# A change to a kernel

A Trainium2 kernel in Tile. Each change is traced through the code before it is run; then its result is given, and at the end why.

## The inputs

From the reference program:

~~~python
D_MODEL = 2048
BATCH = 1
SEQ = 256
DEPTH = 1
N_META = 16
GDN_HEADS = 16
GDN_DK = 128
GDN_DV = 128
CONV_K = 4
CHUNK = 64
FOX_HEADS = 16
FOX_DH = 128
Q_BLOCK = 128
D_FF = 4 * D_MODEL
NORM_EPS = 1e-6
GDN_QK = GDN_HEADS * GDN_DK
GDN_V = GDN_HEADS * GDN_DV
GDN_CONV_DIM = 2 * GDN_QK + GDN_V
FOX_W = FOX_HEADS * FOX_DH
IN_SPLITS = (GDN_CONV_DIM, GDN_V, GDN_HEADS, GDN_HEADS, 3 * FOX_W, FOX_HEADS, D_MODEL, D_MODEL)
N_IN = sum(IN_SPLITS)
IN_SPLIT_IDX = tuple(int(i) for i in np.cumsum(IN_SPLITS)[:-1])
kernel_name = "gdn_fox_gated_hybrid_block"
_drawn_inputs = setup_inputs
def setup_inputs(seed: int = 0) -> dict:
    key = jax.random.key(seed)
    ks = jax.random.split(key, 20)
    f32 = jnp.float32
    nrm = lambda k, shape, scale: jax.random.normal(k, shape, f32) * scale
    gain = lambda k, shape: 1.0 + 0.02 * jax.random.normal(k, shape, f32)
    x = nrm(ks[0], (BATCH, SEQ, D_MODEL), 1.0)
    meta_tokens = nrm(ks[1], (N_META, D_MODEL), 1.0)
    mix_norm_g = gain(ks[2], (DEPTH, D_MODEL))
    w_in = nrm(ks[3], (DEPTH, D_MODEL, N_IN), D_MODEL ** -0.5)
    conv_w = nrm(ks[4], (DEPTH, CONV_K, GDN_CONV_DIM), CONV_K ** -0.5)
    a_log = jnp.log(jax.random.uniform(ks[5], (DEPTH, GDN_HEADS), f32, 1.0, 16.0))
    dt = jnp.exp(jax.random.uniform(ks[6], (DEPTH, GDN_HEADS), f32, math.log(1e-3), math.log(1e-1)))
    dt_bias = dt + jnp.log(-jnp.expm1(-dt))
    gdn_norm_g = gain(ks[7], (DEPTH, GDN_DV))
    w_o_gdn = nrm(ks[8], (DEPTH, GDN_V, D_MODEL), GDN_V ** -0.5)
    fox_q_norm_g = gain(ks[9], (DEPTH, FOX_DH))
    fox_k_norm_g = gain(ks[10], (DEPTH, FOX_DH))
    fox_f_bias = jax.random.uniform(ks[11], (DEPTH, FOX_HEADS), f32, 3.0, 6.0)
    w_o_fox = nrm(ks[12], (DEPTH, FOX_W, D_MODEL), FOX_W ** -0.5)
    w_out = nrm(ks[13], (DEPTH, D_MODEL, D_MODEL), D_MODEL ** -0.5)
    mlp_norm_g = gain(ks[14], (DEPTH, D_MODEL))
    w_up = nrm(ks[15], (DEPTH, D_MODEL, D_FF), D_MODEL ** -0.5)
    w_down = nrm(ks[16], (DEPTH, D_FF, D_MODEL), D_FF ** -0.5)
    final_norm_g = gain(ks[17], (D_MODEL,))
    return {"x": x, "meta_tokens": meta_tokens, "mix_norm_g": mix_norm_g, "w_in": w_in,
            "conv_w": conv_w, "a_log": a_log, "dt_bias": dt_bias, "gdn_norm_g": gdn_norm_g,
            "w_o_gdn": w_o_gdn, "fox_q_norm_g": fox_q_norm_g, "fox_k_norm_g": fox_k_norm_g,
            "fox_f_bias": fox_f_bias, "w_o_fox": w_o_fox, "w_out": w_out, "mlp_norm_g": mlp_norm_g,
            "w_up": w_up, "w_down": w_down, "final_norm_g": final_norm_g}
def setup_inputs(seed=0):
    import zlib
    import numpy as np
    out = dict(_drawn_inputs(seed))
    spreads = {}
    factors = {'mix_norm_g': 4.657,
     'gdn_norm_g': 8.0,
     'fox_q_norm_g': 8.0,
     'fox_k_norm_g': 8.0,
     'mlp_norm_g': 12.695,
     'final_norm_g': 7.906}
    for name, (base, spread) in spreads.items():
        noise = np.random.default_rng([zlib.crc32(name.encode()), seed]).standard_normal(out[name].shape)
        drawn = base * np.exp(spread * noise) if base else spread * noise
        out[name] = __import__('jax').numpy.asarray(drawn.astype(out[name].dtype))
    for name, factor in factors.items():
        out[name] = (out[name] * factor).astype(out[name].dtype)
    return out
~~~

## The kernel

This version passes the check below. Parts that the changes do not touch are left out, as marked.

~~~python
from contextlib import ExitStack
import concourse.bass as bass
import concourse.tile as tile
from concourse import mybir
from concourse.masks import make_identity
from concourse._compat import with_exitstack
F32 = mybir.dt.float32
F32R = mybir.dt.float32r
BF16 = mybir.dt.bfloat16
AF = mybir.ActivationFunctionType
ALU = mybir.AluOpType
AX = mybir.AxisListType
P = 128
D = 2048
KT = D // P
NM = 16
T = NM + 256
H = 16
DFF = 4 * D
EPS = 1e-6
NEG = -1e30
LAST = 8
TMP_BUFS = {"t128": 10, "t272": 10, "t512": 4}
C_Q, C_K, C_V, C_Z = 0, 2048, 4096, 6144
C_B, C_FQ, C_FK, C_FV, C_F = 8192, 8224, 10272, 12320, 14368
C_GA, C_GB = 14384, 16432
@with_exitstack
def hybrid_block(ctx: ExitStack, tc: tile.TileContext, x, meta_tokens, mix_norm_g, w_in, conv_w, a_log,
# ... lines 29 to 31 left out
    xf = x.rearrange("b s d -> (b s) d")
    outf = out.rearrange("b s d -> (b s) d")
    win = w_in.rearrange("l k n -> (l k) n")
    wog = w_o_gdn.rearrange("l k n -> (l k) n")
    wof = w_o_fox.rearrange("l k n -> (l k) n")
# ... lines 37 to 39 left out
    const = ctx.enter_context(tc.tile_pool(name="const", bufs=1))
    big = ctx.enter_context(tc.tile_pool(name="big", bufs=6))
    heads = ctx.enter_context(tc.tile_pool(name="heads", bufs=16))
    tmp = ctx.enter_context(tc.tile_pool(name="tmp", bufs=1, reuse_waits="tile"))
    wraw = ctx.enter_context(tc.tile_pool(name="wraw", bufs=3))
    wspl = ctx.enter_context(tc.tile_pool(name="wspl", bufs=3))
    dram = ctx.enter_context(tc.tile_pool(name="dram", bufs=1, space=bass.MemoryType.DRAM))
    psA = ctx.enter_context(tc.tile_pool(name="psA", bufs=4, space=bass.MemoryType.PSUM))
    psS = ctx.enter_context(tc.tile_pool(name="psS", bufs=4, space=bass.MemoryType.PSUM))
    def tt(shape, name, dtype=F32):
        n = 1
        for d in shape[1:]:
            n *= d
        for size, tag in ((128, "t128"), (272, "t272"), (512, "t512")):
            if n <= size:
                return tmp.tile(shape, dtype, name=name, tag=tag, bufs=TMP_BUFS[tag])
        raise ValueError(n)
    def big_tile(shape, name, dtype=F32):
        return big.tile(shape, dtype, name=name, tag="big")
    def head_tile(name, dtype=F32):
        return heads.tile([P, 256], dtype, name=name, tag="head")
    def ps_tile():
        return psS.tile([P, 512], F32, name="ps", tag="ps")
    def acc_tile():
        return psA.tile([P, 512], F32, name="acc", tag="acc")
    act, dve, pe, pool = nc.scalar, nc.vector, nc.tensor, nc.gpsimd
    def acopy(out, in_, scale=1.0):
        act.activation(out=out, in_=in_, func=AF.Copy, scale=scale)
    def f(ap):
        return ap.bitcast(F32)
    tasks = []
    done = set()
    def pump():
        for g in list(tasks):
            try:
                next(g)
            except StopIteration:
                tasks.remove(g)
    def drain():
        while tasks:
            pump()
    def until(*names):
        while not all(n in done for n in names):
            yield
    def pause(n):
        for _ in range(n):
            yield
    def split(raw, nk, ncol):
        wh = wspl.tile([P, nk, ncol], F32R, name="wh", tag="wh")
        wl = wspl.tile([P, nk, ncol], F32R, name="wl", tag="wl")
        with tc.high_priority():
            acopy(wh, raw)
            dve.tensor_tensor(out=wl, in0=raw, in1=f(wh), op=ALU.subtract)
        return wh, wl
    ahead = []
    def load(wv, c0, ncol, k, per):
        raw = wraw.tile([P, per, ncol], F32, name="raw", tag="raw")
        nc.sync.dma_start(out=raw, in_=wv[:, k:k + per, c0:c0 + ncol])
        return raw
    def stream(w, c0, ncol, nkt, k0=0):
        per = 2048 // ncol
        wv = w.rearrange("(kt p) n -> p kt n", p=P)
        for a in range(0, nkt, per):
            half = per // 2
            cuts = (0, half, per)
            if ahead:
                raw = ahead.pop(0)
                if len(ahead):
                    cuts = (0, 2, 4, per)
            else:
                raw = load(wv, c0, ncol, k0 + a, per)
            for b, e in zip(cuts, cuts[1:]):
                wh, wl = split(raw[:, b:e, :], e - b, ncol)
                for i in range(e - b):
                    yield a + b + i, wh[:, i, :], wl[:, i, :]
    def part(m, kt, i, n0, n1):
        return m[kt // 8][:, kt % 8, i, n0:n1]
    def gemm_ws(w, c0, m, n0, n1):
        n = n1 - n0
        accs = [acc_tile(), acc_tile()]
        for kt, wh, wl in stream(w, c0, 256, KT):
            for c in range(2):
                s = slice(c * P, (c + 1) * P)
                o = accs[c][:, 0:n]
                if n <= 256:
                    pe.matmul(accs[c][:, 0:2 * n].rearrange("p (a n) -> p a n", a=2), wh[:, s],
                              m[kt // 8][:, kt % 8, :, n0:n1], start=(kt == 0), stop=False)
                else:
                    pe.matmul(o, wh[:, s], part(m, kt, 0, n0, n1), start=(kt == 0), stop=False)
                    pe.matmul(o, wh[:, s], part(m, kt, 1, n0, n1), start=False, stop=False)
                pe.matmul(o, wl[:, s], part(m, kt, 0, n0, n1), start=False, stop=(kt == KT - 1))
            pump()
        return accs
    def sum_parts(dst, acc):
        acopy(dst, acc[:, 256:512])
        dve.tensor_tensor(out=dst, in0=acc[:, 0:256], in1=dst, op=ALU.add)
    def gemm_ts(w, c0, lh, ll, nkt, k0=0, last=0, finish=None):
        accs = [acc_tile(), acc_tile()]
        def step(kt, wh, wl, t):
            a, b = lh(kt, t), ll(kt, t)
            pe.matmul(accs[t], a, wh, start=(kt == 0), stop=False)
            pe.matmul(accs[t], a, wl, start=False, stop=False)
            pe.matmul(accs[t], b, wh, start=False, stop=(kt == nkt - 1 - (last if t else 0)))
        for kt, wh, wl in stream(w, c0, 512, nkt, k0):
            for t in range(1 if kt >= nkt - last else 2):
                step(kt, wh, wl, t)
            pump()
        if last:
            finish(0, accs[0], 0, 512)
            finish(1, accs[1], 0, 512)
            for c in (0, 256):
                o = acc_tile()[:, 0:256]
                for kt, wh, wl in stream(w, c0 + c, 256, last, k0 + nkt - last):
                    a, b = lh(kt + nkt - last, 1), ll(kt + nkt - last, 1)
                    pe.matmul(o, a, wh, start=(kt == 0), stop=False)
                    pe.matmul(o, a, wl, start=False, stop=False)
                    pe.matmul(o, b, wh, start=False, stop=(kt == last - 1))
                finish(1, o, c, c + 256)
        return accs
    rs = const.tile([P, 3], F32, name="rs")
    dve.memset(rs, 1.0)
    nh = const.tile([P, 48], F32, name="nh")
    dve.memset(nh, -0.5)
    ph = const.tile([P, 48], F32, name="ph")
    dve.memset(ph, 0.5)
    ones = const.tile([P, P], F32, name="ones")
    dve.memset(ones, 1.0)
    ident = const.tile([P, P], F32, name="ident")
    make_identity(nc, ident)
    pa = tt([16, P], "pa")
    X = big_tile([P, 2, D], "X")
    Xm = big_tile([NM, D], "Xm")
    pb = tt([19, P], "pb")
    with tc.high_priority():
# ... lines 174 to 177 left out
        acopy(tt([P, 3], "wt"), rs)
        wv = win.rearrange("(kt p) n -> p kt n", p=P)
        xv = xf.rearrange("(t p) n -> p t n", p=P)
        for a, b in ((0, 2), (2, 4), (4, 8), (8, 12), (12, 16)):
            nc.sync.dma_start(out=X[:, :, a * P:b * P], in_=xv[:, :, a * P:b * P])
            if a == 0:
                nc.sync.dma_start(out=Xm, in_=meta_tokens)
            if a % 8 == 0:
                ahead.append(wraw.tile([P, 8, 256], F32, name="raw", tag="raw"))
            (nc.scalar if a < 8 else nc.sync).dma_start(out=ahead[-1][:, a % 8:a % 8 + b - a, :],
                                                        in_=wv[:, a:b, C_K:C_K + 256])
        nc.scalar.dma_start(out=pb[0:16], in_=mlp_norm_g.rearrange("l (a p) -> (l a) p", p=P))
        nc.scalar.dma_start(out=pb[16:17], in_=gdn_norm_g)
        nc.scalar.dma_start(out=pb[17:18], in_=fox_q_norm_g)
        nc.scalar.dma_start(out=pb[18:19], in_=fox_k_norm_g)
    ut = const.tile([P, P], F32, name="ut")
    pool.affine_select(out=ut, in_=ones, compare_op=ALU.is_ge, fill=0.0, base=0,
                       pattern=[[1, P]], channel_multiplier=-1)
    identb = const.tile([P, P], BF16, name="identb")
    dve.tensor_copy(out=identb, in_=ident)
    mask_up = const.tile([P, P], F32, name="mask_up")
    dve.tensor_scalar(out=mask_up, in0=ut, scalar1=-1.0, scalar2=-NEG, op0=ALU.add, op1=ALU.mult)
    maskb = const.tile([P, P], BF16, name="maskb")
# ... lines 201 to 203 left out
    def powc(out, in_, e):
        pool.tensor_tensor(out=out, in0=in_, in1=e, op=ALU.pow)
    pT = const.tile([P, 35], F32, name="pT")
    gqk = const.tile([P, 1], F32, name="gqk")
    ps = acc_tile()
    pe.transpose(out=ps[:, 0:16], in_=pa, identity=ident[:16, :16])
    dve.tensor_copy(out=pT[:, 0:16], in_=ps[:, 0:16])
    rp = const.tile([P, 3, 4], F32, name="rp")
    dve.memset(rp, 1.0)
    es = const.tile([P, 3], F32, name="es")
    RU = const.tile([P, T], F32, name="RU")
    def token_row(dst, cols):
        ps = ps_tile()
        n = 0
        for c, r in cols:
            rb = tt([P, P], "rb")
            dve.tensor_scalar(out=rb[:r], in0=ones[:r], scalar1=c, scalar2=None, op0=ALU.mult)
            pe.transpose(out=ps[:, n:n + r], in_=rb[:r], identity=ident[:r, :r])
            n += r
        acopy(dst, ps[:, 0:n])
    def row_scales():
        yield from pause(4)
        for i in range(4):
            q = slice(i * 512, (i + 1) * 512)
            act.activation(out=tt([NM, 512], "sq"), in_=Xm[:, q], func=AF.Square, accum_out=rp[:NM, 0, i:i + 1])
            act.activation(out=tt([P, 512], "sq"), in_=X[:, 0, q], func=AF.Square, accum_out=rp[:, 1, i:i + 1])
            dve.scalar_tensor_tensor(out=tt([P, 512], "sq"), in0=X[:, 1, q], scalar=1.0, in1=X[:, 1, q],
                                     op0=ALU.mult, op1=ALU.mult, accum_out=rp[:, 2, i:i + 1])
            yield
        dve.tensor_reduce(out=rs, in_=rp, axis=AX.X, op=ALU.add)
        dve.tensor_scalar(out=rs, in0=rs, scalar1=1.0 / D, scalar2=EPS, op0=ALU.mult, op1=ALU.add)
        dve.tensor_scalar(out=es, in0=rs, scalar1=EPS, scalar2=None, op0=ALU.mult)
        powc(rs, rs, nh[:, 0:3])
        yield
        token_row(RU, [(rs[:NM, 0:1], NM), (rs[:, 1:2], P), (rs[:, 2:3], P)])
        ps = ps_tile()
        pe.transpose(out=ps[:, 0:19], in_=pb, identity=ident[:19, :19])
        dve.tensor_copy(out=pT[:, 16:35], in_=ps[:, 0:19])
        dve.tensor_tensor(out=gqk, in0=pT[:, 33:34], in1=pT[:, 34:35], op=ALU.mult)
    u = [big_tile([P, 8, 2, T], f"u{i}", F32R) for i in range(2)]
    def prepare_u():
        for kt in range(KT):
            s = slice(kt * P, (kt + 1) * P)
            ps = ps_tile()
            pe.transpose(out=ps[:, 0:NM], in_=Xm[:, s], identity=ident[:NM, :NM])
            for t in range(2):
                pe.transpose(out=ps[:, NM + t * P:NM + (t + 1) * P], in_=X[:, t, s], identity=ident)
            g = pT[:, kt:kt + 1]
            with tc.high_priority():
                acopy(part(u, kt, 0, 0, T), ps[:, 0:T], scale=g)
                dve.scalar_tensor_tensor(out=part(u, kt, 1, 0, T), in0=ps[:, 0:T], scalar=g,
                                         in1=f(part(u, kt, 0, 0, T)), op0=ALU.mult, op1=ALU.subtract)
            yield
    tasks.append(prepare_u())
    for _ in range(2):
        pump()
    tasks.append(row_scales())
    cwT = const.tile([P, 4, 48], F32, name="cwT")
    bc = const.tile([P, 3, H], F32, name="bc")
    sm = const
    def small_columns():
        rawS = wraw.tile([P, KT, 48], F32, name="rawS", tag="raw")
        wv = win.rearrange("(kt p) n -> p kt n", p=P)
        nc.sync.dma_start(out=rawS[:, :, 0:32], in_=wv[:, :, C_B:C_B + 32])
        nc.sync.dma_start(out=rawS[:, :, 32:48], in_=wv[:, :, C_F:C_F + 16])
        pc = [tt([96, P], f"pc{i}") for i in range(2)]
        cwv = conv_w.rearrange("l t (c p) -> (l t c) p", p=P)
        for i in range(2):
            nc.sync.dma_start(out=pc[i], in_=cwv[i * 96:(i + 1) * 96, :])
        nc.sync.dma_start(out=bc[:, 0, :], in_=a_log.partition_broadcast(P))
        nc.sync.dma_start(out=bc[:, 1, :], in_=dt_bias.partition_broadcast(P))
        nc.sync.dma_start(out=bc[:, 2, :], in_=fox_f_bias.partition_broadcast(P))
        yield from pause(6)
        wh, wl = split(rawS, KT, 48)
        acc = acc_tile()
        for kt in range(KT):
            o = acc[:48, 0:T]
            pe.matmul(o, wh[:, kt, :], part(u, kt, 0, 0, T), start=(kt == 0), stop=False)
            pe.matmul(o, wh[:, kt, :], part(u, kt, 1, 0, T), start=False, stop=False)
            pe.matmul(o, wl[:, kt, :], part(u, kt, 0, 0, T), start=False, stop=(kt == KT - 1))
            if kt == 8:
                ps = ps_tile()
                for i in range(2):
                    pe.transpose(out=ps[:, i * 96:(i + 1) * 96], in_=pc[i], identity=ident[:96, :96])
                acopy(cwT.rearrange("p t c -> p (t c)"), ps[:, 0:192])
            if kt % 2:
                yield
        yield from gates(acc)
    gt = sm.tile([P, 3, 48], F32, name="gt")
    beta = sm.tile([P, 3, H], F32, name="beta")
    vv = sm.tile([P, 3, 32], F32, name="vv")
    ea = sm.tile([P, H], F32, name="ea")
    e1 = sm.tile([P, 3, 32], F32, name="e1")
    e2 = sm.tile([P, 3, 32], F32, name="e2")
    e3 = sm.tile([P, 3, 32], F32, name="e3")
    gl = sm.tile([P, 3, 32], F32, name="gl")
    G = sm.tile([P, 3, 32], F32, name="G")
    Gl = sm.tile([P, 2, H], F32, name="Gl")
    eGl = sm.tile([P, 2, H], F32, name="eGl")
    kds = sm.tile([P, 2, H], F32, name="kds")
    eG = sm.tile([P, 2, H], F32, name="eG")
    neG = sm.tile([P, 2, H], F32, name="neG")
    DTm = const.tile([NM, H, NM], F32, name="DTm")
    DT = big_tile([P, 2, H, P], "DT")
    def decay(dst, gcol, n):
        np_, nh_ = dst.partition_size(), dst.shape[1]
        if n == NM:
            dve.tensor_tensor(out=dst, in0=dst, op=ALU.subtract,
                              in1=gcol.rearrange("p (h o) -> p h o", o=1).broadcast_to([np_, nh_, n]))
            dve.tensor_tensor(out=dst, in0=dst, op=ALU.add,
                              in1=mask_up[:np_, 0:n].rearrange("p (o i) -> p o i", o=1).broadcast_to([np_, nh_, n]))
        for h in range(nh_ if n > NM else 0):
            dve.scalar_tensor_tensor(out=dst[:, h, :], in0=dst[:, h, :], scalar=gcol[:, h:h + 1],
                                     in1=mask_up[:np_, 0:n], op0=ALU.subtract, op1=ALU.add)
        act.activation(out=dst, in_=dst, func=AF.Exp)
    dG = dram.tile([32, T], F32, name="dG")
    def gates(acc):
        gs = tt([48, T], "cv")
        acopy(gs, acc[:48, 0:T])
        yield
        ps = ps_tile()
        pe.transpose(out=ps[:NM, 0:48], in_=gs[:, 0:NM], identity=ident[:48, :48])
        for t in range(2):
            pe.transpose(out=ps[:, 48 * (t + 1):48 * (t + 2)], in_=gs[:, NM + t * P:NM + (t + 1) * P],
                         identity=ident[:48, :48])
        dve.memset(gt, 0.0)
        dve.tensor_scalar(out=gt[:NM, 0, :], in0=ps[:NM, 0:48], scalar1=rs[:NM, 0:1], scalar2=None, op0=ALU.mult)
        dve.tensor_tensor(out=gt[:, 1:3, :], in0=ps[:, 48:144].rearrange("p (t c) -> p t c", t=2),
                          in1=rs[:, 1:3].rearrange("p (t o) -> p t o", o=1).broadcast_to([P, 2, 48]), op=ALU.mult)
        act.activation(out=beta, in_=gt[:, :, 0:H], func=AF.Sigmoid)
# ... lines 334 to 375 left out
        ps = ps_tile()
        pe.matmul(ps[:32, 0:NM], G[:NM, 0, :], ident[:NM, :NM], start=True, stop=True)
        for t in range(2):
            pe.matmul(ps[:32, NM + t * P:NM + (t + 1) * P], G[:, 1 + t, :], ident, start=True, stop=True)
        grow = tt([32, T], "th")
        dve.tensor_copy(out=grow, in_=ps[:32, 0:T])
        pool.dma_start(out=dG, in_=grow)
        pool.dma_start(out=DTm, in_=dG[0:H, 0:NM].partition_broadcast(NM))
        for t in range(2):
            pool.dma_start(out=DT[:, t], in_=dG[0:H, NM + t * P:NM + (t + 1) * P].partition_broadcast(P))
        yield from pause(30)
        decay(DTm, G[:NM, 0, 0:H], NM)
        for t in range(2):
            for hq in range(0, H, 4):
                yield from pause(2)
                decay(DT[:, t, hq:hq + 4], G[:, 1 + t, hq:hq + 4], P)
        done.add("DT")
    tasks.append(small_columns())
    def conv_silu(dst, acc, ct, n, lead):
        w = [cwT[:, k, ct:ct + 1] for k in range(4)]
        ca, cv = tt([P, T], "ca"), tt([P, T], "cv")
        m = n - lead
        with tc.high_priority():
            dve.tensor_tensor(out=ca[:, 0:n], in0=acc[:, 0:n], in1=RU[:, T - n:T], op=ALU.mult)
            acopy(cv[:, 0:m], ca[:, lead:n], scale=w[3])
            for d in range(1, 4):
                off = max(0, d - lead)
                dve.scalar_tensor_tensor(out=cv[:, off:m], in0=ca[:, lead + off - d:n - d], scalar=w[3 - d],
                                         in1=cv[:, off:m], op0=ALU.mult, op1=ALU.add)
        act.activation(out=dst, in_=cv[:, 0:m], func=AF.Silu)
    kT = big_tile([P, H, T], "kT")
    XT = big_tile([P, H, 2, P], "XT")
    XTm = const.tile([P, H, NM], F32, name="XTm")
    pool.memset(XTm, 0.0)
    ssk = sm.tile([P, 3, H], F32, name="ssk")
    dve.memset(ssk, 1.0)
    cst = sm.tile([P, 3, H], F32, name="cst")
    nrk = sm.tile([P, 3, H], F32, name="nrk")
    chunks = ((0, NM), (NM, NM + P), (NM + P, T))
    def trans3(dst, src):
        pe.transpose(out=dst[:NM, 0:P], in_=src[:, 0:NM], identity=ident)
        for t in range(2):
            pe.transpose(out=dst[:, (1 + t) * P:(2 + t) * P], in_=src[:, NM + t * P:NM + (t + 1) * P], identity=ident)
    def sumsq3(ps, dst, h):
        jk = tt([P, P], "jk")
        act.activation(out=jk[:NM], in_=ps[:NM, 0:P], func=AF.Square, accum_out=dst[:NM, 0, h:h + 1])
        for t in range(2):
            act.activation(out=jk, in_=ps[:, (1 + t) * P:(2 + t) * P], func=AF.Square,
                           accum_out=dst[:, 1 + t, h:h + 1])
    XT3 = XT.rearrange("p h t i -> p (h t) i")
    HT = 2 * H
    q = [slice(32 * b, 32 * b + 32) for b in range(4)]
    lo, hi = slice(0, 64), slice(64, 128)
    def identity(Y, n):
        pool.memset(Y, 0.0)
        pool.memset(Y.rearrange("p a b -> p (a b)")[:, ::n + 1], 1.0)
    def substitute(N, Y, W, n, np_):
        for c in range(n - 1, 0, -1):
            w = n - c
            wv_ = W[:, 0:c * w].rearrange("p (a b) -> p a b", a=c)
            i = dve.tensor_tensor(out=wv_, in0=N[:, 0:c, c:c + 1].broadcast_to([np_, c, w]),
                                  in1=Y[:, c:c + 1, c:n].broadcast_to([np_, c, w]), op=ALU.mult)
            if c == n - 1:
                tc.keep_in_program_order(i)
            dve.tensor_tensor(out=Y[:, 0:c, c:n], in0=Y[:, 0:c, c:n], in1=wv_, op=ALU.subtract)
            if c % 2 == 0:
                yield
    def invert():
        I = big_tile([P, 4352], "I")
        N3 = I[:, 0:1024].rearrange("p (r c) -> p r c", c=32)
        Y3 = I[:, 1024:2048].rearrange("p (r c) -> p r c", c=32)
        YT = I[:, 2048:4096].rearrange("p (a c) -> p a c", c=64)
        dA = dram.tile([4, HT, 32, 32], F32, name="dA")
        for b in range(4):
            nc.sync.dma_start(out=dA[b].rearrange("a r c -> r a c"), in_=XT3[q[b], :, q[b]])
        nc.sync.dma_start(out=N3, in_=dA.rearrange("b a r c -> (b a) r c"))
        identity(Y3, 32)
        yield from pause(18)
        yield from substitute(N3, Y3, I[:, 4096:4352], 32, P)
        dve.tensor_copy(out=N3, in_=Y3.rearrange("p a b -> p b a"))
        dY = dram.tile([2, 4, HT, 32, 32], F32, name="dY")
        nc.sync.dma_start(out=dY[0].rearrange("b a r c -> (b a) r c"), in_=Y3)
        nc.sync.dma_start(out=dY[1].rearrange("b a r c -> (b a) r c"), in_=N3)
        pool.memset(YT[0:32, :, 32:64], 0.0)
        for b in range(4):
            nc.sync.dma_start(out=XT3[q[b], :, q[b]], in_=dY[0, b].rearrange("a r c -> r a c"))
            if b < 3:
                cs = slice(32, 64) if b == 1 else slice(0, 32)
                nc.sync.dma_start(out=YT[q[b], :, cs], in_=dY[1, b].rearrange("a r c -> r a c"))
        yield from pause(16)
        B1 = I[:, 0:1024].rearrange("p (a c) -> p a c", c=32)
        for j in range(2):
# ... lines 468 to 491 left out
        for j in range(4):
# ... lines 493 to 497 left out
            acopy(B2[hi, js, :], ps[hi])
            yield from pause(2)
        for j in range(4):
            js = slice(8 * j, 8 * j + 8)
# ... lines 502 to 505 left out
            acopy(XT3[lo, js, hi], ps[lo], scale=-1.0)
            yield from pause(2)
        done.add("XT")
    def invert_meta():
        dAm = dram.tile([NM, H, NM], F32, name="dAm")
# ... lines 511 to 513 left out
        Ym = tt([H, NM, NM], "Ym")
        identity(Ym, NM)
        yield from pause(18)
        yield from substitute(Nm, Ym, tt([H, 128], "Wm"), NM, H)
        dYm = dram.tile([H, NM, NM], F32, name="dYm")
        pool.dma_start(out=dYm, in_=Ym)
        pool.dma_start(out=XTm[:NM], in_=dYm.rearrange("h j i -> j h i"))
        yield from pause(8)
        done.add("XTm")
    def key_pair(hp, accs):
        for c in range(2):
            h = 2 * hp + c
            conv_silu(kT[:, h, :], accs[c], 16 + h, T, 0)
        yield from pause(4)
        yield from until("DT")
        pss = []
        for c in range(2):
# ... lines 531 to 537 left out
            jk = tt([P, P], "jk")
            dve.scalar_tensor_tensor(out=jk[:NM, 0:NM], in0=ps[:NM, 256:256 + NM], scalar=1.0, in1=ident[:NM, :NM],
                                     op0=ALU.mult, op1=ALU.mult, accum_out=ssk[:NM, 0, h:h + 1])
            for t in range(2):
                dve.scalar_tensor_tensor(out=jk, in0=ps[:, t * P:(t + 1) * P], scalar=1.0, in1=ident,
                                         op0=ALU.mult, op1=ALU.mult, accum_out=ssk[:, 1 + t, h:h + 1])
            pss.append(ps)
# ... lines 545 to 563 left out
    QF = []
    RQ = sm.tile([P, H, 2], F32, name="RQ")
    def fox_queries(hp, accs):
        for c in range(2):
            QF.append(head_tile("qf"))
            sum_parts(QF[2 * hp + c], accs[c])
        yield from pause(2)
        for h in range(2 * hp, 2 * hp + 2):
            ps = ps_tile()
            for t in range(2):
                pe.transpose(out=ps[:, t * P:(t + 1) * P], in_=QF[h][:, t * P:(t + 1) * P], identity=ident)
            for t in range(2):
                jk = tt([P, P], "jk")
                act.activation(out=jk, in_=ps[:, t * P:(t + 1) * P], func=AF.Square, accum_out=RQ[:, h, t:t + 1])
        yield from pause(2)
        r = RQ[:, 2 * hp:2 * hp + 2, :]
        dve.scalar_tensor_tensor(out=r, in0=es[:, 1:3].rearrange("p (o t) -> p o t", o=1).broadcast_to([P, 2, 2]),
# ... lines 581 to 583 left out
    for c in "kkkkfkkkfkffffff":
        if c == "k":
            tasks.append(key_pair(nk, gemm_ws(win, C_K + nk * 256, u, 0, T)))
            nk += 1
        else:
            tasks.append(fox_queries(nf, gemm_ws(win, C_FQ + nf * 256, u, NM, T)))
            nf += 1
    QT = big_tile([P, H, 256], "QT")
    ssq = sm.tile([P, 2, H], F32, name="ssq")
    oss = sm.tile([P, 2, H], F32, name="oss")
    def query_pair(hp, accs):
# ... lines 595 to 597 left out
        for c in range(2):
            conv_silu(dst[c], accs[c], 2 * hp + c, 260, 4)
        yield from pause(4)
        if "XT" not in done:
            yield from until("XT")
            for c in range(2):
                acopy(QT[:, 2 * hp + c, :], dst[c])
        ps = ps_tile()
# ... lines 606 to 618 left out
    vms = [const.tile([P, P], F32, name=f"vm{i}") for i in range(2)]
    ptms = [const.tile([P, 256], F32, name=f"ptm{i}") for i in range(2)]
# ... lines 621 to 623 left out
    def value_head(h, acc):
# ... lines 625 to 631 left out
        ps = ps_tile()
        trans3(ps, vt)
        vm, kdm, ym = vms[h % 2], kdms[h % 2], yms[h % 2]
        V = tt([P, 2, P], "V")
# ... lines 636 to 638 left out
        ps = ps_tile()
        pe.transpose(out=ps[:NM, 0:P], in_=kT[:, h, 0:NM], identity=ident)
        pe.transpose(out=ps[:, P:2 * P], in_=kk[0], identity=ident)
        acopy(kdm[:NM], ps[:NM, 0:P], scale=kds[:NM, 0, h:h + 1])
        kd = tt([P, P], "kd")
        acopy(kd, ps[:, P:2 * P], scale=kds[:, 1, h:h + 1])
        yield from pause(pace)
        ps = ps_tile()
        pe.matmul(ps[:NM, 0:P], XTm[:, h, :], vm, start=True, stop=True)
        acopy(ym[:NM], ps[:NM, 0:P])
        ps = ps_tile()
# ... lines 650 to 652 left out
        for t in range(2):
            dve.scalar_tensor_tensor(out=kq[:, t, :], in0=ps[:, t * P:(t + 1) * P],
                                     scalar=cst[:, 1 + t, h:h + 1], in1=DT[:, t, h, :],
                                     op0=ALU.mult, op1=ALU.mult)
        yield from pause(pace)
        ps = ps_tile()
        pe.matmul(ps[:, 0:P], kdm, ym, start=True, stop=True)
        S = tt([P, P], "S")
        acopy(S, ps[:, 0:P])
        yield from pause(pace)
        for t in range(2):
            ps = ps_tile()
# ... lines 665 to 669 left out
            acopy(o[:, t, h, :], ps[:, P:2 * P], scale=eG[:, t, h:h + 1])
            yield from pause(pace)
            ps = ps_tile()
            pe.matmul(ps[:, 0:P], XT[:, h, t, :], rhs, start=True, stop=True)
            y = tt([P, P], "y")
            acopy(y, ps[:, 0:P])
            yield from pause(pace)
            ps = ps_tile()
            if t == 0:
                pe.matmul(ps[:, P:2 * P], kd, y, start=True, stop=True)
            pe.matmul(ps[:, 0:P], kq[:, t, :], y, start=True, stop=True)
            if t == 0:
# ... lines 682 to 684 left out
                S = S2
            dve.tensor_tensor(out=o[:, t, h, :], in0=ps[:, 0:P], in1=o[:, t, h, :], op=ALU.add)
            jk = tt([P, P], "jk")
            act.activation(out=jk, in_=o[:, t, h, :], func=AF.Square, accum_out=oss[:, t, h:h + 1])
            yield from pause(pace)
        if h == H - 1:
            done.add("v")
    for hp in range(H // 2):
        accs = gemm_ws(win, C_V + hp * 256, u, 0, T)
        for c in range(2):
            tasks.append(value_head(2 * hp + c, accs[c]))
# ... lines 696 to 698 left out
    NC = big_tile([P, H, T], "NC")
    pool.dma_start(out=NC, in_=dG[H:2 * H, :].partition_broadcast(P))
    RK = big_tile([P, H, T], "RK")
    ssf = sm.tile([P, 3, H], F32, name="ssf")
    dve.memset(ssf, 1.0)
    dR = dram.tile([H, T], F32, name="dR")
    def fox_keys(hp, accs):
# ... lines 706 to 712 left out
        for c in range(2):
            acopy(kf[:, 2 * hp + c, :], src[c])
        yield from pause(2)
        for c in range(2):
            h = 2 * hp + c
            ps = ps_tile()
            trans3(ps, kf[:, h, :])
            sumsq3(ps, ssf, h)
        yield from pause(2)
        if hp % 2:
            h4 = slice(2 * hp - 2, 2 * hp + 2)
# ... lines 724 to 727 left out
            powc(rk, rk, nh[:, 0:12].rearrange("p (a b) -> p a b", a=3))
            yield from pause(8)
            ps = ps_tile()
            pe.matmul(ps[:4, 0:NM], rk[:NM, 0, :], ident[:NM, :NM], start=True, stop=True)
            for t in range(2):
                pe.matmul(ps[:4, NM + t * P:NM + (t + 1) * P], rk[:, 1 + t, :], ident, start=True, stop=True)
            rrow = tt([4, T], "rrow")
            dve.tensor_copy(out=rrow, in_=ps[:4, 0:T])
            pool.dma_start(out=dR[h4], in_=rrow)
            pool.dma_start(out=RK[:, h4, :], in_=dR[h4].partition_broadcast(P))
            yield from pause(8)
            for h in range(2 * hp - 2, 2 * hp + 2):
                dve.scalar_tensor_tensor(out=kf[:, h, :], in0=kf[:, h, :], scalar=gqk, in1=RK[:, h, :],
# ... lines 741 to 743 left out
    for hp in range(H // 2):
        accs = gemm_ws(win, C_FK + hp * 256, u, 0, T)
        tasks.append(fox_keys(hp, accs))
    ybh = big_tile([P, H, 256], "ybh", F32R)
# ... lines 748 to 750 left out
    def fox_head(h, acc):
# ... lines 752 to 754 left out
        ps = ps_tile()
# ... lines 756 to 762 left out
        for t in range(2):
# ... lines 764 to 766 left out
            act.activation(out=tl[:, rng[t]], in_=tl[:, rng[t]], func=AF.Exp, bias=nm[:, t:t + 1],
                           accum_out=su[:, t:t + 1])
        yield from pause(2)
        ps = ps_tile()
        trans3(ps, vt)
# ... lines 772 to 778 left out
        for t in range(2):
            dve.tensor_scalar(out=tl[:, rng[t]], in0=tl[:, rng[t]], scalar1=su[:, t:t + 1], scalar2=None,
                              op0=ALU.mult)
        yield from pause(4)
        ps, ps2 = ps_tile(), ps_tile()
        pe.transpose(out=ps[:, 0:128], in_=tl[:, 16:144], identity=ident)
        pe.transpose(out=ps[:, 128:256], in_=tl[:, 160:288], identity=ident)
        pe.transpose(out=ps[:, 256:384], in_=tl[:, 288:416], identity=ident)
        pe.transpose(out=ps2[:NM, 0:128], in_=tl[:, 0:16], identity=ident)
        pe.transpose(out=ps2[:NM, 128:256], in_=tl[:, 144:160], identity=ident)
        pt = tt([P, 384], "pt")
        acopy(pt, ps[:, 0:384])
        dve.tensor_copy(out=ptm[:NM], in_=ps2[:NM, 0:256])
        yield from pause(2)
        ps = ps_tile()
        pe.matmul(ps[:, 0:256], vn[:, 0, :], pt[:, 0:256], start=True, stop=False)
# ... lines 795 to 799 left out
    for hp in range(H // 2):
        accs = gemm_ws(win, C_FV + hp * 256, u, 0, T)
        for c in range(2):
            tasks.append(fox_head(2 * hp + c, accs[c]))
    drain()
    fac = sm.tile([P, 2, H], F32, name="fac")
# ... lines 806 to 808 left out
    def u_t(i):
        return lambda kt, t: part(u, kt, i, NM + t * P, NM + (t + 1) * P)
    def cols(m):
        return lambda kt, t: m[:, kt, t * P:(t + 1) * P]
# ... lines 813 to 815 left out
    for n in range(4):
        accs = gemm_ts(win, C_Z + n * 512, u_t(0), u_t(1), KT)
        yy = []
        for t in range(2):
# ... lines 820 to 829 left out
        for i in range(2):
            ps = ps_tile()
            for j in range(2):
                for t in range(2):
                    pe.transpose(out=ps[:, (2 * j + t) * P:(2 * j + t + 1) * P],
                                 in_=yy[t][:, (2 * i + j) * P:(2 * i + j + 1) * P], identity=ident)
            hs = slice(4 * n + 2 * i, 4 * n + 2 * i + 2)
            psv = ps.rearrange("p (h t) -> p h t", h=2)
            acopy(yah[:, hs, :], psv, scale=gdn_g)
            dve.scalar_tensor_tensor(out=yal[:, hs, :], in0=psv, scalar=gdn_g, in1=f(yah[:, hs, :]),
                                     op0=ALU.mult, op1=ALU.subtract)
    mT = big_tile([P, KT, 256], "mT")
    def to_T(dst, src, n, scale=None):
        for i in range(2):
            ps = ps_tile()
            for j in range(2):
                for t in range(2):
                    pe.transpose(out=ps[:, (2 * j + t) * P:(2 * j + t + 1) * P],
                                 in_=src[t][:, (2 * i + j) * P:(2 * i + j + 1) * P], identity=ident)
            psv = ps.rearrange("p (h t) -> p h t", h=2)
            hs = slice(4 * n + 2 * i, 4 * n + 2 * i + 2)
            if scale is None:
                acopy(dst[:, hs, :], psv)
            else:
                for j in range(2):
                    k = 4 * n + 2 * i + j
                    hi_, lo_ = part(dst, k, 0, 0, 256), part(dst, k, 1, 0, 256)
                    acopy(hi_, psv[:, j, :], scale=scale(k))
                    dve.scalar_tensor_tensor(out=lo_, in0=psv[:, j, :], scalar=scale(k), in1=f(hi_),
                                             op0=ALU.mult, op1=ALU.subtract)
    for n in range(4):
        accs = gemm_ts(win, C_GA + n * 512, u_t(0), u_t(1), KT)
        sga = []
        for t in range(2):
            sg = tt([P, 512], "sga")
            act.activation(out=sg, in_=accs[t], func=AF.Sigmoid, scale=rs[:, 1 + t:2 + t])
            sga.append(sg)
        accs = gemm_ts(wog, n * 512, cols(yah), cols(yal), KT)
        for t in range(2):
            dve.tensor_tensor(out=sga[t], in0=accs[t], in1=sga[t], op=ALU.mult)
        accs = gemm_ts(win, C_GB + n * 512, u_t(0), u_t(1), KT)
        sgb = []
        for t in range(2):
            sg = tt([P, 512], "sg")
            act.activation(out=sg, in_=accs[t], func=AF.Sigmoid, scale=rs[:, 1 + t:2 + t])
            sgb.append(sg)
        accs = gemm_ts(wof, n * 512, cols(ybh), lambda kt, t: ybl[kt][:, t * P:(t + 1) * P], KT)
        for t in range(2):
            dve.tensor_tensor(out=sgb[t], in0=accs[t], in1=sgb[t], op=ALU.mult)
            dve.tensor_tensor(out=sgb[t], in0=sga[t], in1=sgb[t], op=ALU.add)
        to_T(mT, sgb, n)
    mh = big_tile([P, KT, 256], "mh", F32R)
    ml = big_tile([P, KT, 256], "ml", F32R)
    for k in range(0, KT, 2):
        acopy(mh[:, k:k + 2, :], mT[:, k:k + 2, :])
        dve.tensor_tensor(out=ml[:, k:k + 2, :], in0=mT[:, k:k + 2, :], in1=f(mh[:, k:k + 2, :]), op=ALU.subtract)
    hm = big_tile([P, 2, D], "hm")
    for t in range(2):
        nc.sync.dma_start(out=hm[:, t, :], in_=xf[t * P:(t + 1) * P, :])
    v = [big_tile([P, 8, 2, 256], f"v{i}", F32R) for i in range(2)]
    mss = sm.tile([P, 2, 4], F32, name="mss")
    for n in range(4):
        accs = gemm_ts(wot, n * 512, cols(mh), cols(ml), KT)
        ns = slice(n * 512, (n + 1) * 512)
        for t in range(2):
            dve.tensor_tensor(out=hm[:, t, ns], in0=accs[t], in1=hm[:, t, ns], op=ALU.add)
            jk = tt([P, 512], "sg")
            act.activation(out=jk, in_=hm[:, t, ns], func=AF.Square, accum_out=mss[:, t, n:n + 1])
        to_T(v, [hm[:, t, ns] for t in range(2)], n, lambda k: pT[:, 16 + k:17 + k])
    def rstd(ss, name, n):
        r = sm.tile([P, n], F32, name=name)
        dve.tensor_reduce(out=r, in_=ss, axis=AX.X, op=ALU.add)
        dve.tensor_scalar(out=r, in0=r, scalar1=1.0 / D, scalar2=EPS, op0=ALU.mult, op1=ALU.add)
        powc(r, r, nh[:, 0:n])
        return r
    r2 = rstd(mss, "r2", 2)
    RB = RU[:, 0:256]
    token_row(RB, [(r2[:, t:t + 1], P) for t in range(2)])
    fss = sm.tile([P, 2, 4], F32, name="fss")
    for a in range(2):
        h1h = [big_tile([P, 16, 256], f"h1h{i}", F32R) for i in range(2)]
        h1l0 = big_tile([P, 16, 256], "h1l", F32R)
        h1l = [h1l0[:, k, :] for k in range(16)]
        for fp in range(16):
            accs = gemm_ws(wup, a * 4096 + fp * 256, v, 0, 256)
            for c in range(2):
                k = 2 * fp + c
                t1 = tt([P, 256], "t1")
                sum_parts(t1, accs[c])
                dve.scalar_tensor_tensor(out=t1, in0=t1, scalar=0.0, in1=RB, op0=ALU.max, op1=ALU.mult)
                act.activation(out=t1, in_=t1, func=AF.Square)
                acopy(h1h[k // 16][:, k % 16, :], t1)
                if k >= 16:
                    h1l.append(head_tile("h1l", F32R))
                dve.tensor_tensor(out=h1l[k], in0=t1, in1=f(h1h[k // 16][:, k % 16, :]), op=ALU.subtract)
        if a == 1:
            gF = big_tile([P, D], "gF")
            pool.dma_start(out=gF, in_=final_norm_g.rearrange("(o d) -> o d", o=1).partition_broadcast(P))
        def high(kt, t):
            return h1h[kt // 16][:, kt % 16, t * P:(t + 1) * P]
        def low(kt, t):
            return h1l[kt][:, t * P:(t + 1) * P]
        if a == 0:
            for n in range(4):
                accs = gemm_ts(wdn, n * 512, high, low, 32)
                ns = slice(n * 512, (n + 1) * 512)
                for t in range(2):
                    dve.tensor_tensor(out=hm[:, t, ns], in0=accs[t], in1=hm[:, t, ns], op=ALU.add)
            continue
        def residual(t, c0, c1, acc, ss):
            ns = slice(c0, c1)
            dve.tensor_tensor(out=hm[:, t, ns], in0=acc, in1=hm[:, t, ns], op=ALU.add)
            jk = tt([P, 512], "sg")[:, 0:c1 - c0]
            act.activation(out=jk, in_=hm[:, t, ns], func=AF.Square, accum_out=ss)
        def gain(t, c0, c1):
            dve.tensor_tensor(out=hm[:, t, c0:c1], in0=hm[:, t, c0:c1], in1=gF[:, c0:c1], op=ALU.mult)
        part_ss = [sm.tile([P, 1], F32, name=f"ps{t}") for t in range(2)]
        def finish(t, acc, c0, c1):
            with tc.high_priority():
                if t == 1 and c1 - c0 == 512:
                    dve.tensor_tensor(out=hm[:, t, 1536:D], in0=acc, in1=hm[:, t, 1536:D], op=ALU.add)
                    return
                ss = fss[:, t, 3:4] if c0 == 0 else part_ss[0]
                residual(t, 1536 + c0, 1536 + c1, acc, ss)
                if c1 < 512 or t == 0:
                    r = part_ss[1]
                    dve.tensor_reduce(out=r, in_=fss[:, t:t + 1, :], axis=AX.X, op=ALU.add)
                    dve.tensor_scalar(out=r, in0=r, scalar1=1.0 / D, scalar2=EPS, op0=ALU.mult, op1=ALU.add)
                    gain(t, 1536 + c0, 1536 + c1)
                    if t == 1:
                        return
                else:
                    r = sm.tile([P, 1], F32, name="rl")
                    dve.scalar_tensor_tensor(out=r, in0=ss, scalar=1.0 / D, in1=part_ss[1], op0=ALU.mult, op1=ALU.add)
                powc(r, r, nh[:, 0:1])
                if t == 1:
                    gain(t, 1536 + c0, 1536 + c1)
                for n in (0, 1, 2, 3):
                    ns = slice(n * 512, (n + 1) * 512)
                    if n == 1:
                        acopy(hm[:, t, ns], hm[:, t, ns], scale=r)
                    else:
                        dve.tensor_scalar(out=hm[:, t, ns], in0=hm[:, t, ns], scalar1=r, scalar2=None, op0=ALU.mult)
                    (nc.scalar if n == 1 else nc.sync).dma_start(out=outf[t * P:(t + 1) * P, ns], in_=hm[:, t, ns])
        for n in range(4):
            accs = gemm_ts(wdn, n * 512, high, low, 32, k0=32, last=LAST if n == 3 else 0, finish=finish)
            if n < 3:
                for t in range(2):
                    residual(t, n * 512, (n + 1) * 512, accs[t], fss[:, t, n:n + 1])
                    gain(t, n * 512, (n + 1) * 512)
_INS = ['x', 'meta_tokens', 'mix_norm_g', 'w_in', 'conv_w', 'a_log', 'dt_bias', 'gdn_norm_g', 'w_o_gdn',
        'fox_q_norm_g', 'fox_k_norm_g', 'fox_f_bias', 'w_o_fox', 'w_out', 'mlp_norm_g', 'w_up', 'w_down',
        'final_norm_g']
def kernel(**inputs):
    import numpy as _np
    import concourse.bacc as _bacc
    import concourse.tile as _tile
    from concourse import mybir as _mybir
    from concourse.bass_utils import run_bass_kernel_spmd as _run
    nc = _bacc.Bacc("TRN2", target_bir_lowering=False, num_devices=1)
    arrays, args = {}, []
    for name in _INS:
        a = _np.ascontiguousarray(inputs[name])
        arrays[f"in_{name}_dram"] = a
        args.append(nc.dram_tensor(f"in_{name}_dram", a.shape, _mybir.dt.from_np(a.dtype), kind="ExternalInput").ap())
    args.append(nc.dram_tensor("out_0_dram", (1, 256, 2048), _mybir.dt.float32, kind="ExternalOutput").ap())
    with _tile.TileContext(nc, schedule_with_timeline_sim=True) as tc:
        hybrid_block(tc, *args)
    r = _run(nc, [arrays], core_ids=[0])
    return r.results[0]["out_0_dram"]
~~~

## The check

Each version is built for the chip and then run in the instruction-level simulator with its race detector on. The run must end, and the outputs must be finite and agree with the reference within bounds. A version can fail by a data race, a semaphore race, a deadlock, NaN or inf, wrong values, a read of memory that it has not written, or a refusal by the build. The simulator fills memory that was never written with NaN and refuses most reads of bytes that still belong to an earlier tile. Tile gives a tile its slot at its first write; tiles of one tag take their slots in the order in which the code first writes them, while other ready work may be reordered; a deadlock over slots is found when the kernel is built. The race detector takes semaphore waits and drains, with what follows from them, as order. Queue order serves between TensorE's matmuls and transposes, except in the row-tile case below; on another engine it does not order a compute instruction's write after an earlier compute instruction's read, whatever the distance. It also counts as data races, when nothing orders them, two engines on one PSUM bank and 32-partition quadrant, reads included; two matmuls from different row tiles of one tiling mode into one bank and quadrant; and two Pool instructions in which different Q7 cores both read or both write the same 16 partitions, the cores being counted from each operand's start partition. A wait on an engine's compute instruction covers its earlier compute instructions. Most reads of SBUF or PSUM bytes last written under another tensor's name are refused, padding included.

## Change 1, to the kernel above

~~~diff
--- before.py
+++ after.py
@@ -262,6 +262,7 @@
     bc = const.tile([P, 3, H], F32, name="bc")
     sm = const
     def small_columns():
+        yield from pause(14)
         rawS = wraw.tile([P, KT, 48], F32, name="rawS", tag="raw")
         wv = win.rearrange("(kt p) n -> p kt n", p=P)
         nc.sync.dma_start(out=rawS[:, :, 0:32], in_=wv[:, :, C_B:C_B + 32])
@@ -273,7 +274,7 @@
         nc.sync.dma_start(out=bc[:, 0, :], in_=a_log.partition_broadcast(P))
         nc.sync.dma_start(out=bc[:, 1, :], in_=dt_bias.partition_broadcast(P))
         nc.sync.dma_start(out=bc[:, 2, :], in_=fox_f_bias.partition_broadcast(P))
-        yield from pause(6)
+        yield from pause(8)
         wh, wl = split(rawS, KT, 48)
         acc = acc_tile()
         for kt in range(KT):
@@ -943,7 +944,7 @@
             act.activation(out=jk, in_=hm[:, t, ns], func=AF.Square, accum_out=ss)
         def gain(t, c0, c1):
             dve.tensor_tensor(out=hm[:, t, c0:c1], in0=hm[:, t, c0:c1], in1=gF[:, c0:c1], op=ALU.mult)
-        part_ss = [sm.tile([P, 1], F32, name=f"ps{t}") for t in range(2)]
+        part_ss = [sm.tile([P, 1], F32, name=f"part{t}") for t in range(3)]
         def finish(t, acc, c0, c1):
             with tc.high_priority():
                 if t == 1 and c1 - c0 == 512:
@@ -952,7 +953,7 @@
                 ss = fss[:, t, 3:4] if c0 == 0 else part_ss[0]
                 residual(t, 1536 + c0, 1536 + c1, acc, ss)
                 if c1 < 512 or t == 0:
-                    r = part_ss[1]
+                    r = part_ss[1 + t]
                     dve.tensor_reduce(out=r, in_=fss[:, t:t + 1, :], axis=AX.X, op=ALU.add)
                     dve.tensor_scalar(out=r, in0=r, scalar1=1.0 / D, scalar2=EPS, op0=ALU.mult, op1=ALU.add)
                     gain(t, 1536 + c0, 1536 + c1)
@@ -960,7 +961,7 @@
                         return
                 else:
                     r = sm.tile([P, 1], F32, name="rl")
-                    dve.scalar_tensor_tensor(out=r, in0=ss, scalar=1.0 / D, in1=part_ss[1], op0=ALU.mult, op1=ALU.add)
+                    dve.scalar_tensor_tensor(out=r, in0=ss, scalar=1.0 / D, in1=part_ss[2], op0=ALU.mult, op1=ALU.add)
                 powc(r, r, nh[:, 0:1])
                 if t == 1:
                     gain(t, 1536 + c0, 1536 + c1)
@@ -970,7 +971,7 @@
                         acopy(hm[:, t, ns], hm[:, t, ns], scale=r)
                     else:
                         dve.tensor_scalar(out=hm[:, t, ns], in0=hm[:, t, ns], scalar1=r, scalar2=None, op0=ALU.mult)
-                    (nc.scalar if n == 1 else nc.sync).dma_start(out=outf[t * P:(t + 1) * P, ns], in_=hm[:, t, ns])
+                    (nc.scalar if n == 1 and t == 1 else nc.sync).dma_start(out=outf[t * P:(t + 1) * P, ns], in_=hm[:, t, ns])
         for n in range(4):
             accs = gemm_ts(wdn, n * 512, high, low, 32, k0=32, last=LAST if n == 3 else 0, finish=finish)
             if n < 3:
~~~

### Trace

1. Hunks in order.
- `small_columns` gains `yield from pause(14)` before `rawS` (wraw, tag "raw"), `pc` (tmp, tag "t128") and the loads of `bc`.
- Its later `pause(6)` becomes `pause(8)`, ahead of `split`, `acc_tile()` and the write of `cwT`.
- `part_ss` becomes three [P, 1] const tiles, `part0` to `part2`.
- `r = part_ss[1 + t]` replaces `part_ss[1]`.
- The `rl` line reads `part_ss[2]`.
- The output DMA for n = 1 is issued from scalar only when t = 1, otherwise from sync.

2. Pump count. Before `small_columns` is appended, two pumps run `prepare_u` alone. The next pumps come from `gemm_ws`, one per kt: pumps 1-16 in the first "k" gemm, 17-32 in the second. `pump` walks `list(tasks)` in order: `prepare_u`, `row_scales`, `small_columns`, then any `key_pair`.

3. Old timing. Call 1 issues the loads and takes the first yield of `pause(6)`; calls 1-6 yield. Call 7 splits and runs kt 0 and 1, ending at `if kt % 2: yield`. Calls 8, 9 and 10 run kt 2-3, 4-5 and 6-7. Call 11 runs kt 8, where `acopy(cwT.rearrange("p t c -> p (t c)"), ps[:, 0:192])` stands. So `cwT` was written at pump 11, inside the first gemm.

4. New timing. Calls 1-14 yield in `pause(14)`. Call 15 allocates `rawS` and issues the loads, and calls 15-22 yield in `pause(8)`. Call 23 splits and runs kt 0-1; calls 24, 25 and 26 reach kt 7; call 27 runs kt 8 and writes `cwT`. Pump 27 is kt = 10 of the second gemm. Gates follow at call 31.

5. Does the raw ring change order? `ahead` takes two of the three slots. `rawS` comes at pump 15 (kt 14 of gemm 0), while the second gemm's first `load` comes after pump 16. `rawS` is still the third raw tile, so the order of first writes is unaltered; no slot cycle arises here.

6. Are the u operands ready? By pump 14 `prepare_u` has traced kt 0-15, so the small matmuls at calls 23-30 read written `u`. `row_scales` writes `RU` through `token_row` at its call 10, before any conv. Both close.

7. Who reads `cwT`, and when first? `tasks.append(key_pair(nk, gemm_ws(win, C_K + nk * 256, u, 0, T)))` runs the gemm first, so `key_pair(0)` joins after pump 16. Its first call is in pump 17. Its printed opening is `for c in range(2)` with `conv_silu(kT[:, h, :], accs[c], 16 + h, T, 0)`; no pause or `until` comes before it. `until("DT")` stands only after the convs.

8. `conv_silu` takes `cwT[:, k, ct:ct + 1]` with ct = 16 and 17 as the scale of `acopy(cv[:, 0:m], ca[:, lead:n], scale=w[3])` and as scalars of three `scalar_tensor_tensor` instructions. At pump 17 `small_columns` is in its `pause(8)`; the matching write is ten pumps later in program order.

9. Could Tile reorder the write ahead? Its dependencies follow the order of the code: the read at pump 17 precedes the write at pump 27, which makes the write wait for the read, not the reverse. No other printed line writes `cwT`: it is only `const.tile([P, 4, 48], F32, name="cwT")`, without a memset. Left-out lines 581-583 lie just before the loop and are not guessed at; a write of `cwT` there from the transposes, like the printed one, would need `pc`, which `small_columns` owns. The first conv therefore reads unwritten bytes on every schedule.

10. PSUM. The small gemm's `acc_tile()` is now requested after gemm 1's two accs, so it waits for a gemm 0 acc, which is freed by the `ca` product in `conv_silu`. That product needs `RU` only, so no cycle shows.

11. Final norm. For t = 0, `part_ss[1]` is written and used. For t = 1, c0 = 0 reduces into `part_ss[2]` and returns; c0 = 256 writes `part_ss[0]` through `residual` and computes `rl` from `part_ss[2]`. Every operand is written before its read. The names are new and growth is one tiny tile.

12. The n = 1, t = 0 store on sync still reads `hm` after `acopy` on ScalarE; Tile places that wait. The Trainium skill makes SP and ACT DMAs both hardware-generated, on the same 16 engines, so the store remains legal.

13. The tail changes hold. The added pauses move `cwT`'s only write from pump 11 to pump 27, past its first read at pump 17. The forecast is a read of never-written memory at the first `conv_silu`, met before any NaN could reach an output.

Verdict before the run: it reads memory that it has not written, or goes out of bounds (chance of passing: 4 in 100).

### Result

The version read memory that it had not written, or went out of bounds.

~~~text
RuntimeError: Attempt to read data for sbuf tensor cwT_161 (id: 29) accessed memory that's uninitialized
~~~

## Trying a fix

Steps 8 and 9 found this fault: the message's `cwT_161` is `cwT`, read by `conv_silu` at pump 17 but written at pump 27. The added `pause(14)` set it off. The repair writes `cwT` in call 17, keeping both late loads and the late small gemm.

~~~diff
--- before.py
+++ after.py
@@ -275,5 +275,10 @@
         nc.sync.dma_start(out=bc[:, 1, :], in_=dt_bias.partition_broadcast(P))
         nc.sync.dma_start(out=bc[:, 2, :], in_=fox_f_bias.partition_broadcast(P))
-        yield from pause(8)
+        yield from pause(2)
+        ps = ps_tile()
+        for i in range(2):
+            pe.transpose(out=ps[:, i * 96:(i + 1) * 96], in_=pc[i], identity=ident[:96, :96])
+        acopy(cwT.rearrange("p t c -> p (t c)"), ps[:, 0:192])
+        yield from pause(6)
         wh, wl = split(rawS, KT, 48)
         acc = acc_tile()
@@ -283,9 +288,4 @@
             pe.matmul(o, wh[:, kt, :], part(u, kt, 1, 0, T), start=False, stop=False)
             pe.matmul(o, wl[:, kt, :], part(u, kt, 0, 0, T), start=False, stop=(kt == KT - 1))
-            if kt == 8:
-                ps = ps_tile()
-                for i in range(2):
-                    pe.transpose(out=ps[:, i * 96:(i + 1) * 96], in_=pc[i], identity=ident[:96, :96])
-                acopy(cwT.rearrange("p t c -> p (t c)"), ps[:, 0:192])
             if kt % 2:
                 yield
~~~

In pump 17 `small_columns` stands before `key_pair(0)` in `tasks`, so the write of `cwT` precedes its first read. The pauses still total 8, so the split stays at call 23 and ring orders hold. The `ps` tile is read in the same call. No storage is added. The remaining risk is the later "DT", which lets four key pairs wait together and compete for `ps` slots in lines left out; the printed part shows no cycle. Chance of passing: 85 in 100.

The patched version passed the check.

The run confirms that with `cwT` written in call 17 the whole check passes; the patched version was not run on a chip. This cures the fault and keeps the late loads, the split at call 23 and every other hunk. The transposes now come two calls after the `pc` loads, where change 1 had twelve calls between them. The margin is list order within one pump: `key_pair` still has no `until` for `cwT`.

## Why change 1 failed

The rule that decides the case is that bytes must be written before they are read. It comes from the task's check. Tile keeps dependencies in the order in which the code is traced, so it cannot move a later write ahead of an earlier read.

In the kernel before the change no `until` protected these lines; only the short `pause(6)` did, which placed the write inside the first gemm.

The code settles that a chip would be harmed: the first key heads' convolution taps would be whatever bytes the memory held.

The trace in hindsight. The forecast was right. Steps 4, 7 and 8 decided it, and they hold, as do the old timing in step 3 and the readiness of `u` and `RU` in step 6. Step 9 sets aside left-out lines before the loop; the message confirms that no earlier write of the bytes read existed. The patched version keeps the `part_ss` and store-queue edits, the loads at call 15 and the split at call 23, so its pass bears out steps 5 and 10 to 12 for the check.

To carry over. When a pause is lengthened in a generator task driven by a pump, recount the call that writes each shared tile and compare it with the first read of that tile, in any task, that no `until` places after the write.
